# A change to a kernel

A Trainium2 kernel in Tile for eight cores. Each change is traced through the code before it is run; then its result is given, and at the end why.

## The inputs

From the reference program:

~~~python
D_MODEL = 1024
BATCH = 1
SEQ = 1024
DEPTH = 1
N_META = 16
MIX_WIDTH = D_MODEL
MIX_A = MIX_WIDTH // 2
MIX_B = MIX_WIDTH - MIX_A
N_POOL_GROUPS = 4
POOL_GROUP_DIM = MIX_A // N_POOL_GROUPS
POOL_WINDOWS = (2, 4, 8, 16)
N_CONV_HEADS = 8
CONV_WIDTH = 3
MIX_IN = MIX_A + 3 * MIX_B
N_PEER_HEADS = 8
N_KEYS = 128
N_EXPERTS = N_KEYS * N_KEYS
D_QUERY = 256
D_QUERY_HALF = D_QUERY // 2
PEER_TOPK = 16
TOKEN_BLOCK = 128
EPS = 1e-6
kernel_name = "hymba_pool_shortconv_peer_layer"
_drawn_inputs = setup_float32
def setup_float32(seed: int = 0) -> dict:
    key = jax.random.key(0)
    ks = jax.random.split(key, 16)
    f32 = jnp.float32
    nrm = lambda k, shape, scale: jax.random.normal(k, shape, f32) * scale
    gain = lambda k, shape: 1.0 + 0.02 * jax.random.normal(k, shape, f32)
    return {
        "x": jax.random.normal(ks[0], (BATCH, SEQ, D_MODEL), f32),
        "meta_tokens": nrm(ks[1], (N_META, D_MODEL), 1.0),
        "norm_mix_g": gain(ks[2], (DEPTH, D_MODEL)),
        "w_in": nrm(ks[3], (DEPTH, D_MODEL, MIX_IN), D_MODEL ** -0.5),
        "pool_w": nrm(ks[4], (DEPTH, N_POOL_GROUPS, POOL_GROUP_DIM, POOL_GROUP_DIM), POOL_GROUP_DIM ** -0.5),
        "pool_scale": 1.0 + 0.1 * jax.random.normal(ks[5], (DEPTH, MIX_A), f32),
        "conv_w": nrm(ks[6], (DEPTH, CONV_WIDTH, MIX_B), CONV_WIDTH ** -0.5),
        "norm_a_g": gain(ks[7], (DEPTH, MIX_A)),
        "norm_b_g": gain(ks[8], (DEPTH, MIX_B)),
        "w_out": nrm(ks[9], (DEPTH, MIX_WIDTH, D_MODEL), MIX_WIDTH ** -0.5),
        "norm_ffn_g": gain(ks[10], (DEPTH, D_MODEL)),
        "w_query": nrm(ks[11], (DEPTH, D_MODEL, N_PEER_HEADS * D_QUERY), D_MODEL ** -0.5),
        "sub_keys": nrm(ks[12], (DEPTH, N_PEER_HEADS, 2, N_KEYS, D_QUERY_HALF), D_QUERY_HALF ** -0.5),
        "expert_u": nrm(ks[13], (DEPTH, N_EXPERTS, D_MODEL), D_MODEL ** -0.5),
        "expert_v": nrm(ks[14], (DEPTH, N_EXPERTS, D_MODEL), 0.5),
        "norm_final_g": gain(ks[15], (D_MODEL,)),
    }
def setup_float32(seed=0):
    import zlib
    import numpy as np
    out = dict(_drawn_inputs(seed))
    spreads = {}
    factors = {'meta_tokens': 2.734,
     'norm_a_g': 30.076,
     'norm_b_g': 31.472,
     'norm_final_g': 23.553,
     'norm_ffn_g': 16.868}
    for name, (base, spread) in spreads.items():
        noise = np.random.default_rng([zlib.crc32(name.encode()), seed]).standard_normal(out[name].shape)
        drawn = base * np.exp(spread * noise) if base else spread * noise
        out[name] = __import__('jax').numpy.asarray(drawn.astype(out[name].dtype))
    for name, factor in factors.items():
        out[name] = (out[name] * factor).astype(out[name].dtype)
    return out
def setup_inputs():
    return {k: jnp.asarray(v).astype(jnp.bfloat16) for k, v in setup_float32(0).items()}
~~~

## The kernel

This version passes the check below. Parts that the changes do not touch are left out, as marked.

~~~python
from concourse import mybir
import concourse.bass as bass
from concourse.masks import make_identity
AF = mybir.ActivationFunctionType
OP = mybir.AluOpType
BF = mybir.dt.bfloat16
F32 = mybir.dt.float32
I32 = mybir.dt.int32
U32 = mybir.dt.uint32
GROUPS = [list(range(8))]
FGROUPS = [(0, 1, 2, 3), (4, 5), (6,), (7,)]
EPS = 1e-6
G0 = 17
def input_shard_spec():
    a = ("core_a", "core_b", "hbm")
    return {"expert_u": (None, a, None), "expert_v": (None, a, None)}
def kernel(tc, ins, outs):
    nc = tc.nc
    out = outs[0]
    with tc.sbuf_pool(name="cst", bufs=1) as cst, \
         tc.sbuf_pool(name="big", bufs=1) as big, \
         tc.psum_pool(name="ps", bufs=2) as psp:
        def acc_tile(shape, name):
            return psp.tile(shape, F32, name=name, tag="acc", bufs=4)
        def tr_tile(shape, name, dt=BF):
            return psp.tile(shape, dt, name=name, tag="tr", bufs=2)
        def g_tile(shape, name, dt=F32):
            return psp.tile(shape, dt, name=name, tag="gg", bufs=2)
        ENG = mybir.EngineType
        chc = cst.tile([128, 32], F32, name="chc")
        gfc = cst.tile([128, 16], F32, name="gfc")
        xfT = cst.tile([128, 2, 8, 64], BF, name="xfT")
        gT = cst.tile([128, 3, 128], BF, name="gT")
        skT = cst.tile([128, 16, 128], BF, name="skT")
        ident = cst.tile([128, 128], BF, name="ident")
        identf = cst.tile([128, 128], F32, name="identf")
        onesb = cst.tile([128, 128], BF, name="onesb")
        mhalf = cst.tile([128, 1], F32, name="mhalf")
        epsc = cst.tile([128, 1], F32, name="epsc")
        warm = cst.tile([128, 1], F32, name="warm")
        iotaC = cst.tile([128, 128, 8], BF, name="iotaC")
        Z = cst.tile([128, 112], BF, name="Z")
        xT = big.tile([128, 2, 8, 512], BF, name="xT", tag="xT")
        uv = ins["expert_u"][0].rearrange("(a p) d -> p a d", p=128)
        UN = {}
        UT = {}
        def load_u(a2):
            UN[a2] = cst.tile([128, 2, 1024], BF, name="un%d" % a2, tag="un", bufs=4)
            nc.sync.dma_start(out=UN[a2][:], in_=uv[:, 2 * a2:2 * a2 + 2, :])
        def load_ut(a2, engs):
            for i in range(2):
                a = 2 * a2 + i
                pu = tr_tile([128, 8, 128], "pu")
                for k in range(8):
                    nc.tensor.transpose(pu[:, k, :], UN[a2][:, i, k * 128:(k + 1) * 128], ident[:])
                ut = big.tile([128, 8, 128], BF, name="ut%d" % a, tag="ut", bufs=16)
                if engs[i] == "v":
                    nc.vector.tensor_copy(out=ut[:], in_=pu[:])
                else:
                    nc.scalar.copy(out=ut[:], in_=pu[:])
                UT[a] = ut
        with tc.sbuf_pool(name="fr", bufs=1, reuse_waits="tile") as fr:
            win = big.tile([128, 8, 2048], BF, name="win", tag="b1")
            wiv = ins["w_in"][0].rearrange("(k p) n -> p k n", p=128)
            CH = [0, 1, 4, 6, 5, 7, 2, 3]
            def load_win(q):
                nc.sync.dma_start(out=win[:, :, q * 256:(q + 1) * 256], in_=wiv[:, :, q * 256:(q + 1) * 256])
            rows = fr.tile([32, 128], BF, name="rows")
            rows2 = fr.tile([8, 128], BF, name="rows2")
            hm = fr.tile([32, 1024], BF, name="hm")
            pidu = fr.tile([32, 1], U32, name="pidu")
# ... lines 72 to 76 left out
            xo = fr.tile([128, 1024], BF, name="xo")
# ... lines 78 to 81 left out
            poolw = fr.tile([128, 4, 128], BF, name="poolw")
# ... lines 83 to 85 left out
            wout = big.tile([128, 8, 1024], BF, name="wout", tag="b3")
# ... lines 87 to 91 left out
            skn = cst.tile([128, 16, 128], BF, name="skn", tag="un", bufs=4)
# ... lines 93 to 95 left out
            with tc.manual_schedule(engines={ENG.PE, ENG.DVE, ENG.Activation, ENG.Pool}):
# ... lines 97 to 100 left out
                ri = fr.tile([32, 1], I32, name="ri")
# ... lines 102 to 108 left out
                pf = fr.tile([32, 4], F32, name="pf")
                sel = fr.tile([32, 16], BF, name="sel")
                fold = fr.tile([32, 16], BF, name="fold")
# ... lines 112 to 118 left out
                sqx = fr.tile([128, 8, 144], BF, name="sqx")
                xgT = fr.tile([128, 8, 144], BF, name="xgT")
                xrT = fr.tile([128, 8, 128], BF, name="xrT")
# ... lines 122 to 135 left out
                def xg(b):
                    nc.vector.tensor_tensor(out=xgT[:, 4 * b:4 * b + 4, 16:144], in0=pts[b][:], in1=gmb[:, 4 * b:4 * b + 4, :].to_broadcast([128, 4, 128]), op=OP.mult)
                def xs(b):
                    nc.scalar.activation(out=sqx[:, 4 * b:4 * b + 4, 16:144], in_=pts[b][:], func=AF.Square)
# ... lines 140 to 145 left out
                PJ = {}
                def proj(q):
                    ps = acc_tile([128, 2, 144], "pj%d" % q)
                    for i in range(2):
                        ct = 2 * q + i
                        for k in range(8):
                            nc.tensor.matmul(ps[:, i, :], lhsT=win[:, k, ct * 128:(ct + 1) * 128], rhs=xgT[:, k, :], start=(k == 0), stop=(k == 7))
                    PJ[q] = ps
# ... lines 154 to 156 left out
                rt = fr.tile([128, 144], F32, name="rt")
                rB = fr.tile([128, 144], F32, name="rB")
                rB2 = fr.tile([128, 144], F32, name="rB2")
# ... lines 160 to 164 left out
                f2 = big.tile([128, 8192], F32, name="f2", tag="b2")
                acopy = f2[:, 0:576].rearrange("p (g t) -> p g t", g=4)
                ccopy = f2[:, 576:1152].rearrange("p (g t) -> p g t", g=4)
                u = f2[:, 1152:1728].rearrange("p (g t) -> p g t", g=4)
                hT = f2[:, 2048:3072].rearrange("p (k t) -> p k t", k=8)
                hg = f2[:, 3072:4096].rearrange("p (k t) -> p k t", k=8)
                ybn = f2[:, 4096:4608].rearrange("p (k t) -> p k t", k=4)
                cv = fr.tile([128, 4, 128], F32, name="cv")
                yb = fr.tile([128, 4, 128], F32, name="yb")
                pooled = fr.tile([128, 4, 128], BF, name="pooled")
                yT = fr.tile([128, 8, 128], BF, name="yT")
                sq = fr.tile([128, 8, 128], BF, name="sq")
                sd = fr.tile([128, 2, 128], F32, name="sd")
                rn = fr.tile([128, 2, 128], F32, name="rn")
                PN = {}
                r2 = rB[:].unsqueeze(1).to_broadcast([128, 2, 144])
                r22 = rB2[:].unsqueeze(1).to_broadcast([128, 2, 144])
                CUR = {}
                def a_in(q):
                    nc.vector.tensor_tensor(out=acopy[:, 2 * q:2 * q + 2, :], in0=PJ[q][:], in1=r2, op=OP.mult)
                def a_win(g, eng):
                    cur = acopy[:, g, :]
                    for lv in range(g + 1):
                        sh = 1 << lv
                        lo = 2 * sh - 1
                        nx = fr.tile([128, 144], F32, name="pl", tag="pl%d" % (g == 3), bufs=2)
                        eng.tensor_tensor(out=nx[:, lo:144], in0=cur[:, lo:144], in1=cur[:, lo - sh:144 - sh], op=OP.add)
                        cur = nx
                    CUR[g] = cur
                def a_out(g):
                    nc.vector.scalar_tensor_tensor(out=pooled[:, g, :], in0=CUR[g][:, 16:144], scalar=1.0 / (2 << g), in1=acopy[:, g, 16:144], op0=OP.mult, op1=OP.subtract)
                def a_mix(g):
                    nc.tensor.matmul(py[:, g, :], lhsT=poolw[:, g, :], rhs=pooled[:, g, :], start=True, stop=True)
                def a_sq(g):
                    nc.scalar.activation(out=sq[:, g, :], in_=py[:, g, :], func=AF.Square, scale=chc[:, g:g + 1])
                def c_in(i):
                    nc.vector.tensor_tensor(out=ccopy[:, 2 * i:2 * i + 2, :], in0=PJ[4 + i][:], in1=r22, op=OP.mult)
                def v_in(i):
                    nc.vector.tensor_tensor(out=u[:, 2 * i:2 * i + 2, :], in0=PJ[6 + i][:], in1=ccopy[:, 2 * i:2 * i + 2, :], op=OP.mult)
                    for g in (2 * i, 2 * i + 1):
                        nc.scalar.activation(out=cv[:, g, :], in_=u[:, g, 14:142], func=AF.Copy, scale=chc[:, 12 + g:13 + g])
                def taps(i):
                    for tap in (1, 2):
                        for g in (2 * i, 2 * i + 1):
                            nc.vector.scalar_tensor_tensor(out=cv[:, g, :], in0=u[:, g, 14 + tap:142 + tap], scalar=chc[:, 12 + 4 * tap + g:13 + 4 * tap + g], in1=cv[:, g, :], op0=OP.mult, op1=OP.add)
                    nc.gpsimd.tensor_tensor(out=cv[:, 2 * i:2 * i + 2, :], in0=cv[:, 2 * i:2 * i + 2, :], in1=rB[:, 16:144].unsqueeze(1).to_broadcast([128, 2, 128]), op=OP.mult)
                def b_in(i):
                    sl = slice(2 * i, 2 * i + 2)
                    nc.vector.tensor_tensor(out=yb[:, sl, :], in0=PJ[2 + i][:, :, 16:144], in1=cv[:, sl, :], op=OP.mult)
                    nc.scalar.activation(out=sq[:, 4 + 2 * i:6 + 2 * i, :], in_=yb[:, sl, :], func=AF.Square)
                    nc.gpsimd.tensor_tensor(out=ybn[:, sl, :], in0=yb[:, sl, :], in1=chc[:, 8 + 2 * i:10 + 2 * i].unsqueeze(2).to_broadcast([128, 2, 128]), op=OP.mult)
                def nrm_mm(br, ks):
                    if br not in PN:
                        PN[br] = tr_tile([128, 128], "pn%d" % br, F32)
                    for k in ks:
                        nc.tensor.matmul(PN[br][:], lhsT=onesb[:], rhs=sq[:, 4 * br + k, :], start=(k == 0), stop=(k == 3))
                def nrm(br):
                    nc.scalar.activation(out=sd[:, br, :], in_=PN[br][:], func=AF.Sqrt, scale=1.0 / 512.0, bias=epsc[:])
                proj(0)
# ... lines 224 to 232 left out
                py = g_tile([128, 4, 128], "py")
# ... lines 234 to 254 left out
                nc.vector.reciprocal(out=rn[:, 0, :], in_=sd[:, 0, :])
                proj(5)
                c_in(1)
                for g in range(4):
                    nc.vector.scalar_tensor_tensor(out=yT[:, g, :], in0=py[:, g, :], scalar=gfc[:, 8 + g:9 + g], in1=rn[:, 0, :], op0=OP.mult, op1=OP.mult)
                proj(7)
                v_in(1)
                taps(1)
                proj(2)
                b_in(0)
                proj(3)
                nrm_mm(1, (0, 1))
                b_in(1)
                po = [acc_tile([128, 2, 128], "po%d" % q) for q in range(4)]
                def out_mm(q, br):
                    for i in range(2):
                        dt = 2 * q + i
                        for k in range(4 * br, 4 * br + 4):
                            nc.tensor.matmul(po[q][:, i, :], lhsT=wout[:, k, dt * 128:(dt + 1) * 128], rhs=yT[:, k, :], start=(br == 0 and k == 0 and i == 0), stop=(k == 7 and i == 1))
                out_mm(0, 0)
                nrm_mm(1, (2, 3))
                nrm(1)
                nc.vector.reciprocal(out=rn[:, 1, :], in_=sd[:, 1, :])
                nc.vector.tensor_tensor(out=yT[:, 4:8, :], in0=ybn, in1=rn[:, 1, :].unsqueeze(1).to_broadcast([128, 4, 128]), op=OP.mult)
                out_mm(1, 0)
                out_mm(2, 0)
                sqh = fr.tile([128, 8, 128], BF, name="sqh")
                pnf = tr_tile([128, 128], "pnf", F32)
                for q in range(4):
                    if q == 3:
                        out_mm(3, 0)
                    out_mm(q, 1)
                    sl = slice(2 * q, 2 * q + 2)
                    nc.vector.tensor_tensor(out=hT[:, sl, :], in0=po[q][:], in1=xrT[:, sl, :], op=OP.add)
                    nc.scalar.activation(out=sqh[:, sl, :], in_=hT[:, sl, :], func=AF.Square)
                    nc.gpsimd.tensor_tensor(out=hg[:, sl, :], in0=hT[:, sl, :], in1=chc[:, 24 + 2 * q:26 + 2 * q].unsqueeze(2).to_broadcast([128, 2, 128]), op=OP.mult)
                    if q > 0:
                        for i in range(2):
                            nc.tensor.matmul(pnf[:], lhsT=onesb[:], rhs=sqh[:, 2 * q - 2 + i, :], start=(q == 1 and i == 0), stop=False)
                for i in range(2):
                    nc.tensor.matmul(pnf[:], lhsT=onesb[:], rhs=sqh[:, 6 + i, :], start=False, stop=(i == 1))
                sdf = fr.tile([128, 128], F32, name="sdf")
                rF = fr.tile([128, 128], F32, name="rF")
                nc.scalar.activation(out=sdf[:], in_=pnf[:], func=AF.Sqrt, scale=1.0 / 1024.0, bias=epsc[:])
                for hf in range(2):
                    ts = slice(64 * hf, 64 * hf + 64)
                    nc.vector.reciprocal(out=rF[:, ts], in_=sdf[:, ts])
                    nc.vector.tensor_tensor(out=xfT[:, hf], in0=hg[:, :, ts], in1=rF[:, ts].unsqueeze(1).to_broadcast([128, 8, 64]), op=OP.mult)
                nc.scalar.activation(out=warm[:], in_=sdf[:, 0:1], func=AF.Gelu)
                with tc.collective(replica_groups=GROUPS, shared_outs=[xT[:]], sems=2, stream="ag") as cc:
                    for hf in range(2):
                        cc.remote_dma_broadcast_einops(xT[:, hf], xfT[:, hf].rearrange("p k t -> p (k t)"), remote_sem=cc.sems[hf], repeat="R p f -> S p R f")
                        cc.wait_inc(cc.sems[hf], 16, acquire=[xT[:, hf]])
                load_ut(0, "va")
                load_ut(1, "va")
                h = cst.tile([128, 1024], F32, name="h")
                for hf in range(2):
                    pth = acc_tile([128, 4, 128], "pth%d" % hf)
                    for k in range(4):
                        nc.tensor.transpose(pth[:, k, :], hT[:, 4 * hf + k, :], identf[:])
                    nc.vector.tensor_copy(out=h[:, 512 * hf:512 * hf + 512], in_=pth[:].rearrange("p k t -> p (k t)"))
                for b in range(2):
# ... lines 317 to 321 left out
                    if b == 0:
                        nc.scalar.copy(out=sv, in_=pv_)
                    else:
                        nc.vector.tensor_copy(out=sv, in_=pv_)
                load_ut(2, "va")
                zi = cst.tile([128, 112], F32, name="zi")
                zp = cst.tile([128, 1], I32, name="zp")
                zpf = cst.tile([128, 1], F32, name="zpf")
                nc.gpsimd.iota(iotaC[:], pattern=[[1, 128], [0, 8]], base=0, channel_multiplier=0, allow_small_or_imprecise_dtypes=True)
                nc.gpsimd.iota(zi[:], pattern=[[1, 112]], base=-48, channel_multiplier=0, allow_small_or_imprecise_dtypes=True)
                nc.gpsimd.iota(zp[:], pattern=[[0, 1]], base=0, channel_multiplier=1)
                nc.vector.tensor_scalar(out=zp[:], in0=zp[:], scalar1=15, scalar2=None, op0=OP.bitwise_and)
                nc.vector.tensor_copy(out=zpf[:], in_=zp[:])
                nc.vector.tensor_scalar(out=Z[:], in0=zi[:], scalar1=zpf[:], scalar2=None, op0=OP.is_equal)
                msel = {}
                for n in (16, 32):
                    m = cst.tile([64, 64], F32, name="msel%d" % n)
                    nc.vector.tensor_copy(out=m[:], in_=identf[0:64, 0:64])
                    for s_ in range(n, 64, n):
                        for c0 in range(0, 64, n):
                            s0 = (c0 + s_) % 64
                            nc.vector.tensor_tensor(out=m[:, c0:c0 + n], in0=m[:, c0:c0 + n], in1=identf[0:64, s0:s0 + n], op=OP.add)
                    msel[n] = m
                wq = big.tile([128, 8, 2048], BF, name="wq", tag="b2")
                nc.gpsimd.tensor_copy(out=wq[:, 0, ::256], in_=xT[:, 0, 0, 0:8])
        wqv = ins["w_query"][0].rearrange("(k p) n -> p k n", p=128)
        for q in range(8):
            nc.sync.dma_start(out=wq[:, :, q * 256:(q + 1) * 256], in_=wqv[:, :, q * 256:(q + 1) * 256])
        for a2 in range(3, 8):
            load_u(a2)
        gfin = []
        hq = []
        for fi, fg in enumerate(FGROUPS):
            n = 16 * len(fg)
            cf = 64 // n
            w = 1024 // cf
            gt = cst.tile([64, w], BF, name="gfin%d" % fi)
            ht = cst.tile([64, w], F32, name="hq%d" % fi)
            for c in range(cf):
                nc.sync.dma_start(out=gt[c * n:(c + 1) * n, :], in_=ins["norm_final_g"][c * w:(c + 1) * w].partition_broadcast(n))
                nc.sync.dma_start(out=ht[c * n:(c + 1) * n, :], in_=h[16 * fg[0]:16 * fg[0] + n, c * w:(c + 1) * w])
            gfin.append(gt)
            hq.append(ht)
        act = big.tile([128, 16, 1024], BF, name="act", tag="b1")
        precv = big.tile([128, 8, 1024], BF, name="precv", tag="b3")
        yalls = [nc.dram_tensor("yall%d" % fi, [8, 64, 16 * len(fg) * 16], BF) for fi, fg in enumerate(FGROUPS)]
        units = []
        for a2 in range(8):
            units += [(2 * a2, 0), (2 * a2 + 1, 0), (2 * a2, 1), (2 * a2 + 1, 1)]
        def hidden(ui):
            a, hf = units[ui]
            ph = acc_tile([128, 8, 64], "ph")
            for k in range(8):
                nc.tensor.matmul(ph[:], lhsT=UT[a][:, k, :], rhs=xT[:, hf, :, k * 64:(k + 1) * 64], start=(k == 0), stop=(k == 7))
            av = act[:, a, 512 * hf:512 * hf + 512].rearrange("p (j r t) -> p r j t", j=4, r=8)
            nc.scalar.activation(out=av, in_=ph[:].rearrange("p r (j t) -> p r j t", j=4), func=AF.Gelu)
            if ui % 4 == 2 and 2 < ui // 4 + 2 < 8:
                load_ut(ui // 4 + 2, "aa")
        with tc.manual_schedule(engines={mybir.EngineType.PE}):
            for ui in range(3):
                hidden(ui)
            with tc.sbuf_pool(name="md", bufs=1, reuse_waits="tile") as md:
                qT = md.tile([128, 16, 128], BF, name="qT")
                s = md.tile([128, 16, 128], F32, name="s")
                def query(b):
                    pq = g_tile([128, 4, 128], "pq")
                    for i in range(4):
                        ct = 4 * b + i
                        for k in range(8):
                            nc.tensor.matmul(pq[:, i, :].rearrange("p (a t) -> p a t", a=2), lhsT=wq[:, k, ct * 128:(ct + 1) * 128], rhs=xfT[:, :, k, :], start=(k == 0), stop=(k == 7))
                    nc.scalar.copy(out=qT[:, 4 * b:4 * b + 4, :], in_=pq[:])
                def scores(b):
                    p_s = g_tile([128, 4, 128], "p_s")
                    for i in range(4):
                        ct = 4 * b + i
                        nc.tensor.matmul(p_s[:, i, :], lhsT=qT[:, ct, :], rhs=skT[:, ct, :], start=True, stop=True)
                    nc.scalar.copy(out=s[:, 4 * b:4 * b + 4, :], in_=p_s[:])
# ... lines 399 to 405 left out
                m16 = md.tile([128, 8, 2, 16], F32, name="m16")
                ix = md.tile([128, 8, 2, 16], U32, name="ix")
                ixb = md.tile([128, 8, 2, 16], BF, name="ixb")
                for hd in range(8):
                    for p in range(2):
                        sv = s[:, 2 * hd + p, :]
                        s2 = md.tile([128, 128], F32, name="s2", bufs=2)
# ... lines 413 to 418 left out
                code = md.tile([128, 8, 50], I32, name="code")
                C = md.tile([128, 8, 50], F32, name="C")
# ... lines 421 to 433 left out
                t16 = md.tile([128, 8, 16], F32, name="t16")
                for hd in range(8):
                    c2 = md.tile([128, 50], F32, name="c2", bufs=2)
# ... lines 437 to 439 left out
                d16 = md.tile([128, 8, 16], F32, name="d16")
                nc.vector.tensor_tensor(out=d16[:], in0=t16[:], in1=t16[:, :, 0:1].to_broadcast([128, 8, 16]), op=OP.subtract)
                e16 = md.tile([128, 8, 16], F32, name="e16")
                nc.scalar.activation(out=e16[:], in_=d16[:], func=AF.Exp)
                z8 = md.tile([128, 8], F32, name="z8")
                nc.vector.tensor_reduce(out=z8[:], in_=e16[:], axis=mybir.AxisListType.X, op=OP.add)
                nc.vector.reciprocal(out=z8[:], in_=z8[:])
                gib = md.tile([128, 3, 8, 16], BF, name="gib")
                nc.vector.tensor_tensor(out=gib[:, 2], in0=e16[:], in1=z8[:].unsqueeze(2).to_broadcast([128, 8, 16]), op=OP.mult)
                ab = md.tile([128, 2, 8, 16], I32, name="ab")
# ... lines 450 to 452 left out
                abb = md.tile([128, 2, 8, 16], BF, name="abb")
                nc.vector.tensor_copy(out=abb[:], in_=ab[:])
                iotaA = md.tile([128, 16, 16], BF, name="iotaA")
                nc.gpsimd.iota(iotaA[:], pattern=[[1, 16], [0, 16]], base=0, channel_multiplier=0, allow_small_or_imprecise_dtypes=True)
                for p in range(2):
                    eq = md.tile([128, 8, 16, 16], BF, name="eq", bufs=1)
# ... lines 459 to 469 left out
        with tc.sbuf_pool(name="lt", bufs=1, reuse_waits="tile") as lt:
            grecv = big.tile([128, 8, 8, 256], BF, name="grecv", tag="b2")
            VT = []
            with tc.collective(replica_groups=GROUPS, shared_outs=[grecv[:], precv[:]] + [y_[:, :, :] for y_ in yalls], sems=20, stream="gp") as cc, \
                 tc.manual_schedule(engines={mybir.EngineType.PE}):
                state = {}
                def g_sub(j, sub):
                    if sub == 0:
                        state["Gs"] = lt.tile([128, 128, 16], BF, name="Gs", bufs=2)
                    Gs = state["Gs"]
                    t0 = 16 * j + 8 * sub
                    A = lt.tile([128, 128, 8], BF, name="A", bufs=2)
                    B = lt.tile([128, 128, 8], BF, name="B", bufs=2)
                    Ag = lt.tile([128, 128, 8], BF, name="Ag", bufs=2)
                    bc = lambda i: gT[:, i, t0:t0 + 8].unsqueeze(1).to_broadcast([128, 128, 8])
                    nc.vector.tensor_tensor(out=A[:], in0=iotaC[:], in1=bc(0), op=OP.is_equal)
                    nc.gpsimd.tensor_tensor(out=Ag[:], in0=A[:], in1=bc(2), op=OP.mult)
                    g_send()
                    nc.vector.tensor_tensor(out=B[:], in0=iotaC[:], in1=bc(1), op=OP.is_equal)
                    for tq in range(2):
                        pg = g_tile([128, 4, 128], "pg")
                        for t in range(4):
                            nc.tensor.matmul(pg[:, t, :], lhsT=B[:, :, 4 * tq + t], rhs=Ag[:, :, 4 * tq + t], start=True, stop=True)
                        c = 8 * sub + 4 * tq
                        nc.scalar.copy(out=Gs[:, :, c:c + 4].rearrange("p i t -> p t i"), in_=pg[:])
                    if sub == 1:
                        state["send"] = (j, Gs)
                def g_send():
                    if "send" in state:
                        j, Gs = state.pop("send")
                        cc.remote_dma_broadcast_einops(grecv[:, j], Gs[:].rearrange("p (s a) t -> p s (a t)", s=8), remote_sem=cc.sems[j], rearrange="R p S f -> S p R f")
                        cc.wait_inc(cc.sems[j], 16, acquire=[grecv[:, j]])
                def g_next():
                    if gq:
                        g_sub(*gq.pop(0))
                    else:
                        g_send()
                gq = [(j, sub) for j in range(8) for sub in range(2)]
                for ui in range(G0, 32):
                    hidden(ui)
                    g_next()
                vvw = ins["expert_v"][0].rearrange("(a p) d -> p a d", p=128)
                for a in range(16):
                    vt = big.tile([128, 1024], BF, name="vt%d" % a, tag="ut", bufs=16)
                    nc.sync.dma_start(out=vt[:], in_=vvw[:, a, :])
                    VT.append(vt)
                FS = {}
                def final_sum(fi):
                    fg = FGROUPS[fi]
                    n = 16 * len(fg)
                    cf = 64 // n
                    w = 1024 // cf
                    o = lt.tile([64, w], F32, name="o%d" % fi)
                    y = lt.tile([64, w], BF, name="y%d" % fi)
                    nh = (w + 511) // 512
                    sso = cst.tile([64, 2], F32, name="sso%d" % fi)
                    for hf in range(nh):
                        wn = w // nh
                        sl = slice(hf * wn, (hf + 1) * wn)
                        pf_ = tr_tile([64, wn], "pfin", F32)
                        ops = [(jj, j, c) for jj, j in enumerate(fg) for c in range(cf)]
                        for oi, (jj, j, c) in enumerate(ops):
                            off = c * n + 16 * jj
                            nc.tensor.matmul(pf_[:], lhsT=Z[:, 48 - off:112 - off], rhs=precv[:, j, c * w + hf * wn:c * w + (hf + 1) * wn], start=(oi == 0), stop=(oi == len(ops) - 1))
                        nc.vector.tensor_tensor(out=o[:, sl], in0=pf_[:], in1=hq[fi][:, sl], op=OP.add)
                        nc.scalar.activation(out=y[:, sl], in_=o[:, sl], func=AF.Square, accum_out=sso[:, hf:hf + 1])
                    if nh == 2:
                        nc.vector.tensor_tensor(out=sso[:, 0:1], in0=sso[:, 0:1], in1=sso[:, 1:2], op=OP.add)
                    FS[fi] = (o, y, sso, n, cf, w)
                def final_out(fi):
                    o, y, sso, n, cf, w = FS[fi]
                    fg = FGROUPS[fi]
                    src = sso[:, 0:1]
                    if cf > 1:
                        pm = tr_tile([64, 1], "pm", F32)
                        nc.tensor.matmul(pm[:], lhsT=msel[n][:], rhs=sso[:, 0:1], start=True, stop=True)
                        src = pm[:]
                    t = cst.tile([64, 1], F32, name="rt%d" % fi)
                    nc.vector.tensor_scalar(out=t[:], in0=src, scalar1=1.0 / 1024.0, scalar2=EPS, op0=OP.mult, op1=OP.add)
                    ro = cst.tile([64, 1], F32, name="ro%d" % fi)
                    nc.gpsimd.tensor_tensor(out=ro[:], in0=t[:], in1=mhalf[0:64, :], op=OP.pow)
                    nc.vector.scalar_tensor_tensor(out=y[:], in0=o[:, 0:w], scalar=ro[:], in1=gfin[fi][:], op0=OP.mult, op1=OP.mult)
                    yall = yalls[fi]
                    cc.remote_dma_broadcast_einops(yall[:, :, :], y[:], remote_sem=cc.sems[16 + fi], repeat="R p f -> S R p f")
                    cc.wait_inc(cc.sems[16 + fi], 16, acquire=[yall[:, :, :]])
                    r0 = 16 * fg[0]
                    for c in range(cf):
                        nc.sync.dma_start(out=out[0].rearrange("(r q) d -> r q d", r=8)[:, r0:r0 + n, c * w:(c + 1) * w], in_=yall[:, c * n:(c + 1) * n, :])
                inside = {5: 0, 6: 1, 7: 2}
                for j in range(8):
                    for ah in range(2):
                        av = act[:, 8 * ah:8 * ah + 8, j * 128:(j + 1) * 128].rearrange("p a (r t) -> p a r t", r=8)
                        gv = grecv[:, j].rearrange("p r (a t) -> p a r t", t=16)[:, 8 * ah:8 * ah + 8]
                        nc.vector.tensor_tensor(out=av, in0=av, in1=gv, op=OP.mult)
                    pv = [acc_tile([128, 512], "pv%d" % i) for i in range(2)]
                    for a in range(16):
# ... lines 566 to 569 left out
                        if a == 6 and j in inside:
                            final_sum(inside[j])
                        if a == 11 and j in inside:
                            final_out(inside[j])
                    pS = lt.tile([128, 1024], BF, name="pS", bufs=2)
                    nc.vector.tensor_copy(out=pS[:, 0:512], in_=pv[0][:])
                    nc.scalar.copy(out=pS[:, 512:1024], in_=pv[1][:])
                    cc.remote_dma_broadcast_einops(precv[:, j], pS[:], remote_sem=cc.sems[8 + j], rearrange="R (S p) f -> S (R p) f")
                    cc.wait_inc(cc.sems[8 + j], 16, acquire=[precv[:, j]])
                final_sum(3)
                final_out(3)
~~~

## The check

Each version is built for the chip and then run in the instruction-level simulator with its race detector on. The run must end, and the outputs must be finite and agree with the reference within bounds. A version can fail by a data race, a semaphore race, a deadlock, NaN or inf, wrong values, a read of memory that it has not written, or a refusal by the build. The simulator fills memory that was never written with NaN and refuses most reads of bytes that still belong to an earlier tile. Tile gives a tile its slot at its first write; tiles of one tag take their slots in the order in which the code first writes them, while other ready work may be reordered; a deadlock over slots is found when the kernel is built.

## Change 1, to the kernel above

~~~diff
--- before.py
+++ after.py
@@ -10,7 +10,7 @@
 GROUPS = [list(range(8))]
 FGROUPS = [(0, 1, 2, 3), (4, 5), (6,), (7,)]
 EPS = 1e-6
-G0 = 17
+G0 = 13
 def input_shard_spec():
     a = ("core_a", "core_b", "hbm")
     return {"expert_u": (None, a, None), "expert_v": (None, a, None)}
@@ -39,7 +39,8 @@
         epsc = cst.tile([128, 1], F32, name="epsc")
         warm = cst.tile([128, 1], F32, name="warm")
         iotaC = cst.tile([128, 128, 8], BF, name="iotaC")
-        Z = cst.tile([128, 112], BF, name="Z")
+        Z = cst.tile([128, 3, 128], BF, name="Z")
+        ZI = {1: 0, 2: 1, 4: 2}
         xT = big.tile([128, 2, 8, 512], BF, name="xT", tag="xT")
         uv = ins["expert_u"][0].rearrange("(a p) d -> p a d", p=128)
         UN = {}
@@ -168,7 +169,6 @@
                 u = f2[:, 1152:1728].rearrange("p (g t) -> p g t", g=4)
                 hT = f2[:, 2048:3072].rearrange("p (k t) -> p k t", k=8)
                 hg = f2[:, 3072:4096].rearrange("p (k t) -> p k t", k=8)
-                ybn = f2[:, 4096:4608].rearrange("p (k t) -> p k t", k=4)
                 cv = fr.tile([128, 4, 128], F32, name="cv")
                 yb = fr.tile([128, 4, 128], F32, name="yb")
                 pooled = fr.tile([128, 4, 128], BF, name="pooled")
@@ -207,12 +207,12 @@
                     for tap in (1, 2):
                         for g in (2 * i, 2 * i + 1):
                             nc.vector.scalar_tensor_tensor(out=cv[:, g, :], in0=u[:, g, 14 + tap:142 + tap], scalar=chc[:, 12 + 4 * tap + g:13 + 4 * tap + g], in1=cv[:, g, :], op0=OP.mult, op1=OP.add)
-                    nc.gpsimd.tensor_tensor(out=cv[:, 2 * i:2 * i + 2, :], in0=cv[:, 2 * i:2 * i + 2, :], in1=rB[:, 16:144].unsqueeze(1).to_broadcast([128, 2, 128]), op=OP.mult)
+                    (nc.gpsimd, nc.vector)[i].tensor_tensor(out=cv[:, 2 * i:2 * i + 2, :], in0=cv[:, 2 * i:2 * i + 2, :], in1=rB[:, 16:144].unsqueeze(1).to_broadcast([128, 2, 128]), op=OP.mult)
                 def b_in(i):
                     sl = slice(2 * i, 2 * i + 2)
                     nc.vector.tensor_tensor(out=yb[:, sl, :], in0=PJ[2 + i][:, :, 16:144], in1=cv[:, sl, :], op=OP.mult)
                     nc.scalar.activation(out=sq[:, 4 + 2 * i:6 + 2 * i, :], in_=yb[:, sl, :], func=AF.Square)
-                    nc.gpsimd.tensor_tensor(out=ybn[:, sl, :], in0=yb[:, sl, :], in1=chc[:, 8 + 2 * i:10 + 2 * i].unsqueeze(2).to_broadcast([128, 2, 128]), op=OP.mult)
+                    nc.gpsimd.tensor_tensor(out=yT[:, 4 + 2 * i:6 + 2 * i, :], in0=yb[:, sl, :], in1=chc[:, 8 + 2 * i:10 + 2 * i].unsqueeze(2).to_broadcast([128, 2, 128]), op=OP.mult)
                 def nrm_mm(br, ks):
                     if br not in PN:
                         PN[br] = tr_tile([128, 128], "pn%d" % br, F32)
@@ -252,61 +252,86 @@
                 taps(0)
                 nrm_mm(0, range(4))
                 nrm(0)
-                nc.vector.reciprocal(out=rn[:, 0, :], in_=sd[:, 0, :])
                 proj(5)
                 c_in(1)
-                for g in range(4):
+                nc.vector.reciprocal(out=rn[:, 0, :], in_=sd[:, 0, :])
+                def a_fin(g):
                     nc.vector.scalar_tensor_tensor(out=yT[:, g, :], in0=py[:, g, :], scalar=gfc[:, 8 + g:9 + g], in1=rn[:, 0, :], op0=OP.mult, op1=OP.mult)
                 proj(7)
                 v_in(1)
+                a_fin(0)
                 taps(1)
                 proj(2)
                 b_in(0)
+                a_fin(1)
+                a_fin(2)
+                a_fin(3)
                 proj(3)
+                hA = f2[:, 5120:6144].rearrange("p (k t) -> p k t", k=8)
+                po = {}
+                def out_mm(q, br):
+                    if (q // 2, br) not in po:
+                        po[(q // 2, br)] = acc_tile([128, 4, 128], "po%d%d" % (q // 2, br))
+                    for i in range(2):
+                        dt = 2 * q + i
+                        for k in range(4):
+                            nc.tensor.matmul(po[(q // 2, br)][:, dt % 4, :], lhsT=wout[:, 4 * br + k, dt * 128:(dt + 1) * 128], rhs=yT[:, 4 * br + k, :], start=(k == 0), stop=(k == 3))
+                sqh = fr.tile([128, 8, 128], BF, name="sqh")
+                pnf = g_tile([128, 128], "pnf")
+                rb4 = rn[:, 1, :].unsqueeze(1).to_broadcast([128, 2, 128])
+                def h_a(q):
+                    sl = slice(2 * q, 2 * q + 2)
+                    ps_ = slice(2 * (q % 2), 2 * (q % 2) + 2)
+                    nc.vector.tensor_tensor(out=hA[:, sl, :], in0=po[(q // 2, 0)][:, ps_, :], in1=xrT[:, sl, :], op=OP.add)
+                def h_b(q):
+                    sl = slice(2 * q, 2 * q + 2)
+                    ps_ = slice(2 * (q % 2), 2 * (q % 2) + 2)
+                    nc.vector.tensor_tensor(out=hT[:, sl, :], in0=po[(q // 2, 1)][:, ps_, :], in1=rb4, op=OP.mult)
+                    nc.vector.tensor_tensor(out=hT[:, sl, :], in0=hT[:, sl, :], in1=hA[:, sl, :], op=OP.add)
+                    nc.scalar.activation(out=sqh[:, sl, :], in_=hT[:, sl, :], func=AF.Square)
+                    nc.gpsimd.tensor_tensor(out=hg[:, sl, :], in0=hT[:, sl, :], in1=chc[:, 24 + 2 * q:26 + 2 * q].unsqueeze(2).to_broadcast([128, 2, 128]), op=OP.mult)
+                def h_n(q):
+                    for i in range(2):
+                        nc.tensor.matmul(pnf[:], lhsT=onesb[:], rhs=sqh[:, 2 * q + i, :], start=(q == 0 and i == 0), stop=(q == 3 and i == 1))
+                out_mm(0, 0)
                 nrm_mm(1, (0, 1))
                 b_in(1)
-                po = [acc_tile([128, 2, 128], "po%d" % q) for q in range(4)]
-                def out_mm(q, br):
-                    for i in range(2):
-                        dt = 2 * q + i
-                        for k in range(4 * br, 4 * br + 4):
-                            nc.tensor.matmul(po[q][:, i, :], lhsT=wout[:, k, dt * 128:(dt + 1) * 128], rhs=yT[:, k, :], start=(br == 0 and k == 0 and i == 0), stop=(k == 7 and i == 1))
-                out_mm(0, 0)
+                out_mm(1, 0)
                 nrm_mm(1, (2, 3))
                 nrm(1)
+                h_a(0)
                 nc.vector.reciprocal(out=rn[:, 1, :], in_=sd[:, 1, :])
-                nc.vector.tensor_tensor(out=yT[:, 4:8, :], in0=ybn, in1=rn[:, 1, :].unsqueeze(1).to_broadcast([128, 4, 128]), op=OP.mult)
-                out_mm(1, 0)
+                out_mm(0, 1)
+                out_mm(1, 1)
                 out_mm(2, 0)
-                sqh = fr.tile([128, 8, 128], BF, name="sqh")
-                pnf = tr_tile([128, 128], "pnf", F32)
-                for q in range(4):
-                    if q == 3:
-                        out_mm(3, 0)
-                    out_mm(q, 1)
-                    sl = slice(2 * q, 2 * q + 2)
-                    nc.vector.tensor_tensor(out=hT[:, sl, :], in0=po[q][:], in1=xrT[:, sl, :], op=OP.add)
-                    nc.scalar.activation(out=sqh[:, sl, :], in_=hT[:, sl, :], func=AF.Square)
-                    nc.gpsimd.tensor_tensor(out=hg[:, sl, :], in0=hT[:, sl, :], in1=chc[:, 24 + 2 * q:26 + 2 * q].unsqueeze(2).to_broadcast([128, 2, 128]), op=OP.mult)
-                    if q > 0:
-                        for i in range(2):
-                            nc.tensor.matmul(pnf[:], lhsT=onesb[:], rhs=sqh[:, 2 * q - 2 + i, :], start=(q == 1 and i == 0), stop=False)
-                for i in range(2):
-                    nc.tensor.matmul(pnf[:], lhsT=onesb[:], rhs=sqh[:, 6 + i, :], start=False, stop=(i == 1))
+                h_b(0)
+                h_a(1)
+                h_b(1)
+                h_a(2)
+                out_mm(2, 1)
+                h_n(0)
+                h_b(2)
+                h_n(1)
+                out_mm(3, 0)
+                h_a(3)
+                out_mm(3, 1)
+                h_b(3)
+                h_n(2)
+                h_n(3)
                 sdf = fr.tile([128, 128], F32, name="sdf")
                 rF = fr.tile([128, 128], F32, name="rF")
                 nc.scalar.activation(out=sdf[:], in_=pnf[:], func=AF.Sqrt, scale=1.0 / 1024.0, bias=epsc[:])
+                load_ut(0, "aa")
                 for hf in range(2):
                     ts = slice(64 * hf, 64 * hf + 64)
                     nc.vector.reciprocal(out=rF[:, ts], in_=sdf[:, ts])
                     nc.vector.tensor_tensor(out=xfT[:, hf], in0=hg[:, :, ts], in1=rF[:, ts].unsqueeze(1).to_broadcast([128, 8, 64]), op=OP.mult)
-                nc.scalar.activation(out=warm[:], in_=sdf[:, 0:1], func=AF.Gelu)
                 with tc.collective(replica_groups=GROUPS, shared_outs=[xT[:]], sems=2, stream="ag") as cc:
                     for hf in range(2):
                         cc.remote_dma_broadcast_einops(xT[:, hf], xfT[:, hf].rearrange("p k t -> p (k t)"), remote_sem=cc.sems[hf], repeat="R p f -> S p R f")
                         cc.wait_inc(cc.sems[hf], 16, acquire=[xT[:, hf]])
-                load_ut(0, "va")
-                load_ut(1, "va")
+                load_ut(1, "av")
+                nc.scalar.activation(out=warm[:], in_=sdf[:, 0:1], func=AF.Gelu)
                 h = cst.tile([128, 1024], F32, name="h")
                 for hf in range(2):
                     pth = acc_tile([128, 4, 128], "pth%d" % hf)
@@ -323,45 +348,57 @@
                         nc.scalar.copy(out=sv, in_=pv_)
                     else:
                         nc.vector.tensor_copy(out=sv, in_=pv_)
-                load_ut(2, "va")
-                zi = cst.tile([128, 112], F32, name="zi")
+                zi = cst.tile([128, 128], F32, name="zi")
                 zp = cst.tile([128, 1], I32, name="zp")
-                zpf = cst.tile([128, 1], F32, name="zpf")
+                zpf = cst.tile([128, 3], F32, name="zpf")
                 nc.gpsimd.iota(iotaC[:], pattern=[[1, 128], [0, 8]], base=0, channel_multiplier=0, allow_small_or_imprecise_dtypes=True)
-                nc.gpsimd.iota(zi[:], pattern=[[1, 112]], base=-48, channel_multiplier=0, allow_small_or_imprecise_dtypes=True)
+                nc.gpsimd.iota(zi[:], pattern=[[1, 128]], base=-64, channel_multiplier=0, allow_small_or_imprecise_dtypes=True)
                 nc.gpsimd.iota(zp[:], pattern=[[0, 1]], base=0, channel_multiplier=1)
                 nc.vector.tensor_scalar(out=zp[:], in0=zp[:], scalar1=15, scalar2=None, op0=OP.bitwise_and)
-                nc.vector.tensor_copy(out=zpf[:], in_=zp[:])
-                nc.vector.tensor_scalar(out=Z[:], in0=zi[:], scalar1=zpf[:], scalar2=None, op0=OP.is_equal)
+                nc.vector.tensor_copy(out=zpf[:, 0:1], in_=zp[:])
+                for cf, i in ZI.items():
+                    if i > 0:
+                        nc.vector.tensor_scalar(out=zpf[:, i:i + 1], in0=zpf[:, 0:1], scalar1=float(cf), scalar2=None, op0=OP.mult)
+                    nc.vector.tensor_scalar(out=Z[:, i, :], in0=zi[:], scalar1=zpf[:, i:i + 1], scalar2=None, op0=OP.is_equal)
                 msel = {}
                 for n in (16, 32):
+                    cf = 64 // n
                     m = cst.tile([64, 64], F32, name="msel%d" % n)
-                    nc.vector.tensor_copy(out=m[:], in_=identf[0:64, 0:64])
-                    for s_ in range(n, 64, n):
-                        for c0 in range(0, 64, n):
-                            s0 = (c0 + s_) % 64
-                            nc.vector.tensor_tensor(out=m[:, c0:c0 + n], in0=m[:, c0:c0 + n], in1=identf[0:64, s0:s0 + n], op=OP.add)
+                    iv = identf[0:64, 0:64].rearrange("k (t c) -> k t c", c=cf)
+                    mv = m[:].rearrange("k (t c) -> k t c", c=cf)
+                    nc.vector.tensor_copy(out=mv, in_=iv[:, :, 0:1].to_broadcast([64, n, cf]))
+                    for c in range(1, cf):
+                        nc.vector.tensor_tensor(out=mv, in0=mv, in1=iv[:, :, c:c + 1].to_broadcast([64, n, cf]), op=OP.add)
                     msel[n] = m
                 wq = big.tile([128, 8, 2048], BF, name="wq", tag="b2")
                 nc.gpsimd.tensor_copy(out=wq[:, 0, ::256], in_=xT[:, 0, 0, 0:8])
         wqv = ins["w_query"][0].rearrange("(k p) n -> p k n", p=128)
-        for q in range(8):
-            nc.sync.dma_start(out=wq[:, :, q * 256:(q + 1) * 256], in_=wqv[:, :, q * 256:(q + 1) * 256])
-        for a2 in range(3, 8):
-            load_u(a2)
         gfin = []
         hq = []
-        for fi, fg in enumerate(FGROUPS):
-            n = 16 * len(fg)
-            cf = 64 // n
-            w = 1024 // cf
-            gt = cst.tile([64, w], BF, name="gfin%d" % fi)
-            ht = cst.tile([64, w], F32, name="hq%d" % fi)
-            for c in range(cf):
-                nc.sync.dma_start(out=gt[c * n:(c + 1) * n, :], in_=ins["norm_final_g"][c * w:(c + 1) * w].partition_broadcast(n))
-                nc.sync.dma_start(out=ht[c * n:(c + 1) * n, :], in_=h[16 * fg[0]:16 * fg[0] + n, c * w:(c + 1) * w])
-            gfin.append(gt)
-            hq.append(ht)
+        with tc.manual_schedule(engines={ENG.SP}):
+            for q in range(8):
+                nc.sync.dma_start(out=wq[:, :, q * 256:(q + 1) * 256], in_=wqv[:, :, q * 256:(q + 1) * 256])
+            for a2 in range(3, 7):
+                load_u(a2)
+            for fi, fg in enumerate(FGROUPS):
+                n = 16 * len(fg)
+                cf = 64 // n
+                w = 1024 // cf
+                gt = cst.tile([64, w], BF, name="gfin%d" % fi)
+                ht = cst.tile([64, w], F32, name="hq%d" % fi)
+                nc.sync.dma_start(out=gt[:].rearrange("(t c) f -> t c f", c=cf), in_=ins["norm_final_g"][:].partition_broadcast(n).rearrange("t (c f) -> t c f", c=cf))
+                nc.sync.dma_start(out=ht[:].rearrange("(t c) f -> t c f", c=cf), in_=h[16 * fg[0]:16 * fg[0] + n, :].rearrange("t (c f) -> t c f", c=cf))
+                gfin.append(gt)
+                hq.append(ht)
+            load_u(7)
+        hqs = []
+        for part in range(2):
+            t = cst.tile([64, 256], BF, name="hqs%d" % part)
+            if part == 0:
+                nc.gpsimd.tensor_copy(out=t[:], in_=hq[3][:])
+            else:
+                nc.gpsimd.tensor_tensor(out=t[:], in0=hq[3][:], in1=hqs[0][:], op=OP.subtract)
+            hqs.append(t)
         act = big.tile([128, 16, 1024], BF, name="act", tag="b1")
         precv = big.tile([128, 8, 1024], BF, name="precv", tag="b3")
         yalls = [nc.dram_tensor("yall%d" % fi, [8, 64, 16 * len(fg) * 16], BF) for fi, fg in enumerate(FGROUPS)]
@@ -375,7 +412,7 @@
                 nc.tensor.matmul(ph[:], lhsT=UT[a][:, k, :], rhs=xT[:, hf, :, k * 64:(k + 1) * 64], start=(k == 0), stop=(k == 7))
             av = act[:, a, 512 * hf:512 * hf + 512].rearrange("p (j r t) -> p r j t", j=4, r=8)
             nc.scalar.activation(out=av, in_=ph[:].rearrange("p r (j t) -> p r j t", j=4), func=AF.Gelu)
-            if ui % 4 == 2 and 2 < ui // 4 + 2 < 8:
+            if ui % 4 == 1 and ui // 4 + 2 < 8:
                 load_ut(ui // 4 + 2, "aa")
         with tc.manual_schedule(engines={mybir.EngineType.PE}):
             for ui in range(3):
@@ -475,12 +512,12 @@
                 state = {}
                 def g_sub(j, sub):
                     if sub == 0:
-                        state["Gs"] = lt.tile([128, 128, 16], BF, name="Gs", bufs=2)
+                        state["Gs"] = lt.tile([128, 128, 16], BF, name="Gs", bufs=3)
                     Gs = state["Gs"]
                     t0 = 16 * j + 8 * sub
-                    A = lt.tile([128, 128, 8], BF, name="A", bufs=2)
-                    B = lt.tile([128, 128, 8], BF, name="B", bufs=2)
-                    Ag = lt.tile([128, 128, 8], BF, name="Ag", bufs=2)
+                    A = lt.tile([128, 128, 8], BF, name="A", bufs=3)
+                    B = lt.tile([128, 128, 8], BF, name="B", bufs=3)
+                    Ag = lt.tile([128, 128, 8], BF, name="Ag", bufs=3)
                     bc = lambda i: gT[:, i, t0:t0 + 8].unsqueeze(1).to_broadcast([128, 128, 8])
                     nc.vector.tensor_tensor(out=A[:], in0=iotaC[:], in1=bc(0), op=OP.is_equal)
                     nc.gpsimd.tensor_tensor(out=Ag[:], in0=A[:], in1=bc(2), op=OP.mult)
@@ -507,7 +544,12 @@
                 gq = [(j, sub) for j in range(8) for sub in range(2)]
                 for ui in range(G0, 32):
                     hidden(ui)
-                    g_next()
+                    if ui >= G0 + 1:
+                        g_next()
+                xl = big.tile([128, 4096], F32, name="xl", tag="xT")
+                pSv = xl[:, 2048:3072].bitcast(BF).rearrange("p (b f) -> p b f", b=2)
+                yv = xl[:, 3072:4096].bitcast(BF)
+                FO = [0, 1024, 1536, 1792]
                 vvw = ins["expert_v"][0].rearrange("(a p) d -> p a d", p=128)
                 for a in range(16):
                     vt = big.tile([128, 1024], BF, name="vt%d" % a, tag="ut", bufs=16)
@@ -519,19 +561,25 @@
                     n = 16 * len(fg)
                     cf = 64 // n
                     w = 1024 // cf
-                    o = lt.tile([64, w], F32, name="o%d" % fi)
-                    y = lt.tile([64, w], BF, name="y%d" % fi)
+                    o = xl[0:64, FO[fi]:FO[fi] + w]
+                    y = yv[0:64, FO[fi]:FO[fi] + w]
                     nh = (w + 511) // 512
                     sso = cst.tile([64, 2], F32, name="sso%d" % fi)
                     for hf in range(nh):
                         wn = w // nh
                         sl = slice(hf * wn, (hf + 1) * wn)
                         pf_ = tr_tile([64, wn], "pfin", F32)
+                        if fi == 3:
+                            for part in range(2):
+                                nc.tensor.matmul(pf_[:], lhsT=ident[0:64, 0:64], rhs=hqs[part][:], start=(part == 0), stop=False)
                         ops = [(jj, j, c) for jj, j in enumerate(fg) for c in range(cf)]
                         for oi, (jj, j, c) in enumerate(ops):
-                            off = c * n + 16 * jj
-                            nc.tensor.matmul(pf_[:], lhsT=Z[:, 48 - off:112 - off], rhs=precv[:, j, c * w + hf * wn:c * w + (hf + 1) * wn], start=(oi == 0), stop=(oi == len(ops) - 1))
-                        nc.vector.tensor_tensor(out=o[:, sl], in0=pf_[:], in1=hq[fi][:, sl], op=OP.add)
+                            off = c + 16 * jj * cf
+                            nc.tensor.matmul(pf_[:], lhsT=Z[:, ZI[cf], 64 - off:128 - off], rhs=precv[:, j, c * w + hf * wn:c * w + (hf + 1) * wn], start=(oi == 0 and fi != 3), stop=(oi == len(ops) - 1))
+                        if fi == 3:
+                            o = pf_[:]
+                        else:
+                            nc.vector.tensor_tensor(out=o[:, sl], in0=pf_[:], in1=hq[fi][:, sl], op=OP.add)
                         nc.scalar.activation(out=y[:, sl], in_=o[:, sl], func=AF.Square, accum_out=sso[:, hf:hf + 1])
                     if nh == 2:
                         nc.vector.tensor_tensor(out=sso[:, 0:1], in0=sso[:, 0:1], in1=sso[:, 1:2], op=OP.add)
@@ -548,13 +596,12 @@
                     nc.vector.tensor_scalar(out=t[:], in0=src, scalar1=1.0 / 1024.0, scalar2=EPS, op0=OP.mult, op1=OP.add)
                     ro = cst.tile([64, 1], F32, name="ro%d" % fi)
                     nc.gpsimd.tensor_tensor(out=ro[:], in0=t[:], in1=mhalf[0:64, :], op=OP.pow)
-                    nc.vector.scalar_tensor_tensor(out=y[:], in0=o[:, 0:w], scalar=ro[:], in1=gfin[fi][:], op0=OP.mult, op1=OP.mult)
+                    nc.vector.scalar_tensor_tensor(out=y, in0=o[:, 0:w], scalar=ro[:], in1=gfin[fi][:], op0=OP.mult, op1=OP.mult)
                     yall = yalls[fi]
-                    cc.remote_dma_broadcast_einops(yall[:, :, :], y[:], remote_sem=cc.sems[16 + fi], repeat="R p f -> S R p f")
+                    cc.remote_dma_broadcast_einops(yall[:, :, :], y, remote_sem=cc.sems[16 + fi], repeat="R p f -> S R p f")
                     cc.wait_inc(cc.sems[16 + fi], 16, acquire=[yall[:, :, :]])
                     r0 = 16 * fg[0]
-                    for c in range(cf):
-                        nc.sync.dma_start(out=out[0].rearrange("(r q) d -> r q d", r=8)[:, r0:r0 + n, c * w:(c + 1) * w], in_=yall[:, c * n:(c + 1) * n, :])
+                    nc.sync.dma_start(out=out[0].rearrange("(r q) d -> r q d", r=8)[:, r0:r0 + n, :], in_=yall[:, :, :].rearrange("r (t c) f -> r t (c f)", c=cf))
                 inside = {5: 0, 6: 1, 7: 2}
                 for j in range(8):
                     for ah in range(2):
@@ -571,10 +618,10 @@
                             final_sum(inside[j])
                         if a == 11 and j in inside:
                             final_out(inside[j])
-                    pS = lt.tile([128, 1024], BF, name="pS", bufs=2)
+                    pS = pSv[:, j % 2, :]
                     nc.vector.tensor_copy(out=pS[:, 0:512], in_=pv[0][:])
                     nc.scalar.copy(out=pS[:, 512:1024], in_=pv[1][:])
-                    cc.remote_dma_broadcast_einops(precv[:, j], pS[:], remote_sem=cc.sems[8 + j], rearrange="R (S p) f -> S (R p) f")
+                    cc.remote_dma_broadcast_einops(precv[:, j], pS, remote_sem=cc.sems[8 + j], rearrange="R (S p) f -> S (R p) f")
                     cc.wait_inc(cc.sems[8 + j], 16, acquire=[precv[:, j]])
                 final_sum(3)
                 final_out(3)
~~~

### Trace

1. The hunks, in order.
 - `G0` goes from 17 to 13.
 - `Z` becomes [128, 3, 128], with `ZI` mapping cf to a plane.
 - `ybn` goes. The branch-b product is written by Pool into `yT[:, 4:8]`, and the second `rB` multiply moves to DVE.
 - The output projection splits into `po[(half, br)]` on tag `acc`. `hA` is f2[5120:6144] and `pnf` moves to tag `gg`.
 - `load_ut(0)`, `load_ut(2)` and `warm` move.
 - `zi`, `zpf`, `msel` and the row order of `hq`/`gfin` become (t c).
 - SP gets a manual order, with `load_u(7)` last. `hqs` is new.
 - `load_ut` is called at `ui % 4 == 1`.
 - `Gs`, `A`, `B` and `Ag` get 3 buffers, and `g_next` starts one unit later.
 - `xl` takes tag `xT` and holds `o`, `y` and `pS`. Group 3 adds h by matmul. The output is stored by one DMA.

2. G0: the loop runs ui 13..31 and calls `g_next` for 14..31, 18 calls. `gq` has 16 items, so call 17 reaches `g_send` for j=7 and call 18 finds no "send" and does nothing. The lines that call hidden(3..12) are left out. No printed line contradicts them following `G0`.

3. Z: does each matmul select the right row? Z[p, i, x] = (x−64 == cf·(p%16)). Column m of slice 64−off is x = m+64−off, so m = off + cf·(p%16) = cf·(16jj + p%16) + c.
 - That is row t·cf+c.
 - Largest off: 48 for cf=1, 33 for cf=2, 3 for cf=4. The slices lie in 16..128.
 - `zpf` column 0 is written before columns 1 and 2 read it.

4. msel: the sum over c of ident[k, t·cf+c] is 1 exactly where k//cf = t, broadcast over the cf columns. It adds the cf partial sums of one token, which matches the new row order.

5. Branch b: does taking `rn` out keep the value? `rn` varies only over tokens, the free dim of po, so `po[(.,1)] * rb4` equals the old product. `rn[:, 1]` is written by the reciprocal before `h_b(0)`. `yT[:, 4:8]` is written by `b_in(0)` and `b_in(1)`, both before `out_mm(0, 1)`. `cv` for i=1 is finished by DVE before `b_in(1)`. `a_fin(0..3)` precede `out_mm(0, 0)`.

6. acc slots, 4 banks. The last projections written are 5, 7, 2, 3.
 - po00 takes projection 5's bank (freed by `c_in(1)`), po01 takes 7's (`v_in(1)`), po10 takes 2's (`b_in(0)`) and po11 takes 3's (`b_in(1)`).
 - All these readers are issued earlier and wait on nothing later.
 - pth0 takes po00's, freed by `h_a(1)`.
 - No cycle arises.

7. Can a `start` in a shared bank destroy a partial sum? Each column group runs k=0..3 to its end before the next starts. The Trainium skill's PSUM page says first_mm clears bits and not data, so finished columns survive. `out_mm(3, 0)` writes po10's bank after `h_a(2)` read it, and `out_mm(3, 1)` writes po11's after `h_b(2)`. Tile orders same-bank accesses within one tensor. Those DVE reads need only earlier matmuls.

8. pnf: `py` and `pnf` are two gg tiles against two buffers. `h_n(0)..h_n(3)` run in order with one start and one stop. `sqh` of each q is written by `h_b(q)` before it. `hA` lies beyond `hg` (ends at 4096) and inside 8192.

9. UT and un slots: load_ut(2) comes at ui=1, then 3 at 5, 4 at 9, 5 at 13, 6 at 17, 7 at 21. Pair a2 is first read at ui=4·a2, so each comes in time. `un` has 4 slots: three UN tiles and `skn` (their order is left out), then 3..6, then 7 after UN[3]. Does the fixed SP order block? load_u(5) and (6) wait at most for load_ut(2), at ui=1, whose units need no wq. `ht` needs h, made in the front part. load_u(7) waits for ui=5 and is read at ui=21. No wait points backwards.

10. `ht[:].rearrange("(t c) f -> t c f", c=cf)`: the SBUF destination's second dim steps one partition for cf=2 and 4. The Trainium skill's DMA page warns that on silicon the DGE takes the partition from dim 0 only and puts later steps inside that row. If the check modelled that, odd rows of `ht` would stay unwritten and `hqs` or `final_sum` would read unwritten rows. The page says such a pattern builds, and exempts a destination walked through a shape register. In flat partition·row indexing, row t·cf+c receives h[r0+t, c·w:(c+1)·w], exactly what steps 3 and 4 need. No printed line shows which lowering applies, so this stays open and is the main doubt.

11. xl: xT is 2·8·512·2 = 16384 B, and xl is 4096·4 = 16384 B. The last reader of xT is hidden(31). The first write of xl is `pS` at j=0, so Tile's slot release orders it.
 - `o` occupies 0..2047.
 - `pSv` is 2048 bf16 in words 2048..3071, and `yv` is 2048 bf16 in 3072..4095.
 - FO+w ends at 1024, 1536, 1792 and 2048, so the regions are disjoint.
 - `pSv[:, j % 2]` is rewritten at j+2 while send j may still read it. This is a WAR on overlapping bytes of one tile, which Tile's access history tracks.

12. Group 3: `ident[0:64, 0:64]` with `hqs` (hi, then lo) opens the group, and the Z matmuls continue with start False; four ops end it. hi+lo keeps about 16 bits of h. `o = pf_[:]` is [64, 256] and sl is 0:256. ACT reads it for the square. DVE's `scalar_tensor_tensor` reads it later through sso → pm → ro, so the two bank reads are ordered. It has one PSUM tensor input, which is legal. `pm` takes the other tr slot, whose earlier user is finished. Pool touches only SBUF (`hq`, `hqs`, `ro`).

13. Output store: yall [8, 64, w] read as r t (c f) has c and f contiguous, so the last dim is 1024, matching out[.., r0:r0+n, :]. The row order agrees with step 3.

14. Space: lt now holds 3·4096 + 9·2048 = 30 KiB, against 36 KiB before with o, y and pS. cst grows by about 1.6 KiB. The whole total cannot be formed from the printed lines.

15. Weighing: indices, slots, PSUM groups and queue orders close. The riskiest new access is the partition-splitting DMA into `ht` and `gt` (step 10). The next is xl over xT, closed by the slot release after hidden(31). If step 10 fails, it would show as a read of unwritten rows. The forecast is a pass, with that doubt kept.

Verdict before the run: it passes the check (chance of passing: 66 in 100).

### Result

The version read memory that it had not written, or went out of bounds.

~~~text
concourse.bass_interp.WorkerFailure: Worker process crashed during simulation: 1 (exit code 1), 2 (exit code 1), 3 (exit code 1), 4 (exit code 1), 5 (exit code 1), 6 (exit code 1), 7 (exit code 1), 8 (exit code 1)
Worker 1 raised ValueError: gfin1_693: access pattern [[1024, 32], [1, 1024]] at element offset 0, with 2-byte elements, spans bytes [0, 2048) of each partition, counted from the tensor's first byte there, but the tensor's bytes there are [0, 1024). On trn2 a run past the end does not wrap into the next partition: it lands on whatever is allocated after the tensor in the same one. Keep the access inside the tensor, or allocate one tensor that covers the whole range
(The other workers' errors are in this exception's `raised`, and on stderr.)
~~~

## Trying a fix

Step 10 names it. `gfin1` has cf=2, w=512: c and f fuse into [1, 1024], 2048 bytes against a 1024-byte row. `gfin2`, `gfin3` and `hq1` to `hq3` share the slip. One DMA per c must leave partitions to dim 0, stepping cf rows.

~~~diff
--- before.py
+++ after.py
@@ -387,6 +387,7 @@
                 gt = cst.tile([64, w], BF, name="gfin%d" % fi)
                 ht = cst.tile([64, w], F32, name="hq%d" % fi)
-                nc.sync.dma_start(out=gt[:].rearrange("(t c) f -> t c f", c=cf), in_=ins["norm_final_g"][:].partition_broadcast(n).rearrange("t (c f) -> t c f", c=cf))
-                nc.sync.dma_start(out=ht[:].rearrange("(t c) f -> t c f", c=cf), in_=h[16 * fg[0]:16 * fg[0] + n, :].rearrange("t (c f) -> t c f", c=cf))
+                for c in range(cf):
+                    nc.sync.dma_start(out=gt[:].rearrange("(t c) f -> t c f", c=cf)[:, c, :], in_=ins["norm_final_g"][c * w:(c + 1) * w].partition_broadcast(n))
+                    nc.sync.dma_start(out=ht[:].rearrange("(t c) f -> t c f", c=cf)[:, c, :], in_=h[16 * fg[0]:16 * fg[0] + n, c * w:(c + 1) * w])
                 gfin.append(gt)
                 hq.append(ht)
~~~

Each destination becomes [[cf·w, n], [1, w]] at offset c·w, so its run ends with the row, and the c values fill all 64 rows in the (t c) order that `Z` and `msel` expect. DMAs rise from 8 to 16, with no new space and the same waits. A partition step of 2 or 4 in dim 0 must be accepted, and every later access of the change is still unrun; a pass is likelier than not. Chance of passing: 77 in 100.

The patched version passed the check.

The run confirms that the patch cures the fault; the kernel then passes whole, though the patched version was not run on a chip. "DMAs rise from 8 to 16" is false: cf is 1, 2, 4 and 4, so the two loads make 22 DMAs. The change's one-DMA load per tile is given up for the `gt` and `ht` tiles with cf above 1; its merged output store and (t c) row order stay.

## Why change 1 failed

The rule is on the Trainium skill's DMA page: the DGE takes an SBUF operand's partition from dim 0 alone, and a later step runs on inside that partition. Before the change, slices `c * n:(c + 1) * n` stepped partitions in dim 0 only. On a chip the pattern mis-addresses: half of group `(4, 5)`'s rows miss their data, and bytes allocated after the tile are overwritten.

The trace in hindsight. Step 10 found the deciding access and then let it go. It quoted the `ht` load and the page's warning, but closed with "No printed line shows which lowering applies, so this stays open".

The printed call is a plain `nc.sync.dma_start` with a static view and no shape register, so the exemption it mentions has nothing to attach to. Multiplying out the view for cf = 2 against one row settles the case before the run. Step 10 allowed instead for flat partition·row indexing, a reading that the DMA page rejects.

Its "odd rows" holds for cf = 2 only; at cf = 4 three rows in four are missed. It also worked from `ht`, although `gt` is loaded first and is the tensor named. Step 15 then kept this as a doubt under a pass. Its "it would show as a read of unwritten rows" was wrong too: the run stopped at the load itself, whose pattern leaves the tile's bytes. Step 13's similar view is sound because `yall` is in DRAM.

To carry over. When a change merges several DMAs into one by splitting the partition dim of an SBUF tile with `rearrange`, write out the [step, count] pairs and compare everything after dim 0 with the bytes of one row; a later dim that steps whole rows runs past the tile in the same partition, unless the access is a destination walked through a DGE shape register.
